# A change to a kernel

A Trainium2 kernel in raw Bass. Each change is traced through the code before it is run; then its result is given, and at the end why.

## The inputs

From the reference program:

~~~python
D_MODEL = 1024
BATCH = 1
SEQ = 512
DEPTH = 2
N_MEM = 256
EPS = 1e-6
MLA_HEADS = 8
MLA_Q_RANK = 384
MLA_KV_RANK = 256
MLA_NOPE = 64
MLA_ROPE = 32
MLA_V = 64
ROPE_BASE = 10000.0
Q_BLOCK = 128
HG_HEADS = 4
HG_KEY = 128
HG_VAL = 128
HG_CHUNK = 64
HG_KW = HG_HEADS * HG_KEY
HG_VW = HG_HEADS * HG_VAL
GM_GROUPS = 4
GM_GROUP_CH = 128
GM_CHUNK = 128
GM_WIDTH = GM_GROUPS * GM_GROUP_CH
X_HEADS = 4
X_HEAD_DIM = D_MODEL // X_HEADS
D_FF = -(-8 * D_MODEL // (3 * 256)) * 256
IN_SIZES = (MLA_Q_RANK, MLA_KV_RANK, MLA_ROPE,
            HG_KW, HG_KW, HG_VW, HG_VW,
            2 * GM_WIDTH,
            3 * D_MODEL)
IN_WIDTH = sum(IN_SIZES)
kernel_name = "hybrid_mla_hgrn2_gmlp_block"
_drawn_inputs = setup_inputs
def setup_inputs(seed: int = 0) -> dict:
    key = jax.random.key(seed)
    ks = iter(jax.random.split(key, 40))
    f32 = jnp.float32
    def w(shape, fan_in):
        return jax.random.normal(next(ks), shape, f32) * fan_in ** -0.5
    def gain(shape):
        return 1.0 + 0.05 * jax.random.normal(next(ks), shape, f32)
    L = DEPTH
    x = jax.random.normal(next(ks), (BATCH, SEQ, D_MODEL), f32)
    mem = jax.random.normal(next(ks), (BATCH, N_MEM, D_MODEL), f32)
    offset = jax.random.randint(next(ks), (BATCH, 1), 0, 1024, dtype=jnp.int32)
    positions = offset + jnp.arange(SEQ, dtype=jnp.int32)[None, :]
    return {
        "x": x, "mem": mem, "positions": positions,
        "mix_norm": gain((L, D_MODEL)),
        "w_in": w((L, D_MODEL, IN_WIDTH), D_MODEL),
        "mla_q_norm": gain((L, MLA_Q_RANK)),
        "mla_w_uq": w((L, MLA_Q_RANK, MLA_HEADS * (MLA_NOPE + MLA_ROPE)), MLA_Q_RANK),
        "mla_kv_norm": gain((L, MLA_KV_RANK)),
        "mla_w_ukv": w((L, MLA_KV_RANK, MLA_HEADS * (MLA_NOPE + MLA_V)), MLA_KV_RANK),
        "hg_lower_bounds": 0.5 * jax.random.normal(next(ks), (L, HG_KW), f32),
        "hg_head_norm": gain((L, HG_VAL)),
        "gm_ln_g": gain((L, GM_WIDTH)),
        "gm_ln_b": 0.02 * jax.random.normal(next(ks), (L, GM_WIDTH), f32),
        "gm_w_s": w((L, GM_GROUPS, GM_CHUNK, GM_CHUNK), GM_CHUNK),
        "gm_b_s": 1.0 + 0.02 * jax.random.normal(next(ks), (L, GM_GROUPS, GM_CHUNK), f32),
        "w_branch_a": w((L, MLA_HEADS * MLA_V, D_MODEL), MLA_HEADS * MLA_V),
        "w_branch_b": w((L, HG_VW, D_MODEL), HG_VW),
        "w_branch_c": w((L, GM_WIDTH, D_MODEL), GM_WIDTH),
        "w_mix_out": w((L, D_MODEL, D_MODEL), D_MODEL),
        "xa_norm": gain((L, D_MODEL)),
        "mem_norm": gain((L, D_MODEL)),
        "xa_w_q": w((L, D_MODEL, D_MODEL), D_MODEL),
        "xa_w_kv": w((L, D_MODEL, 2 * D_MODEL), D_MODEL),
        "xa_w_o": w((L, D_MODEL, D_MODEL), D_MODEL),
        "ffn_norm": gain((L, D_MODEL)),
        "ffn_w_in": w((L, D_MODEL, 2 * D_FF), D_MODEL),
        "ffn_w_out": w((L, D_FF, D_MODEL), D_FF),
        "final_norm": gain((D_MODEL,)),
    }
def setup_inputs(seed=0):
    import zlib
    import numpy as np
    out = dict(_drawn_inputs(seed))
    spreads = {}
    factors = {'mla_q_norm': 8.0,
     'mla_kv_norm': 6.441,
     'hg_lower_bounds': 12.187,
     'gm_ln_g': 3.35,
     'gm_ln_b': 8.0,
     'gm_b_s': 6.175,
     'xa_norm': 8.0,
     'mem_norm': 5.479}
    for name, (base, spread) in spreads.items():
        noise = np.random.default_rng([zlib.crc32(name.encode()), seed]).standard_normal(out[name].shape)
        drawn = base * np.exp(spread * noise) if base else spread * noise
        out[name] = __import__('jax').numpy.asarray(drawn.astype(out[name].dtype))
    for name, factor in factors.items():
        out[name] = (out[name] * factor).astype(out[name].dtype)
    return out
~~~

## The kernel

This version passes the check below. Parts that the changes do not touch are left out, as marked.

~~~python
from contextlib import ExitStack
import numpy as np
import concourse.bass as bass
from concourse import mybir
F32 = mybir.dt.float32
F32R = mybir.dt.float32r
BF16 = mybir.dt.bfloat16
I32 = mybir.dt.int32
ALU = mybir.AluOpType
ACT = mybir.ActivationFunctionType
AX = mybir.AxisListType
P = 128
DM, T, L, NM = 1024, 512, 2, 256
EPS = 1e-6
# ... lines 15 to 21 stand in the diff
FT = FF // P
O_CQ, O_CKV = 0, QR
# ... lines 24 to 35 left out
for _n, _k, _l in VECS:
    VROW[_n], VCUR[_n], VN[_n] = _r, _c, _k
# ... lines 38 to 48 stand in the diff
def constants():
    c = np.zeros((P, CCOLS), np.float32)
    i = np.arange(P)
    c[:, C_ID:C_ID + P] = np.eye(P)
    half = ROPE // 2
    c[:, C_TRI:C_TRI + P] = i[:, None] <= i[None, :]
# ... lines 55 to 69 stand in the diff
    return c
PART_OF = [(3,), (0, 1), (2,)]
# ... lines 72 to 74 left out
def key_blocks(blocks):
    return [(kb, [i for i in blocks if i >= kb]) for kb in range(max(blocks) + 1)]
# ... lines 77 to 94 stand in the diff
    for s in range(PARTS):
        now, f = (f[:3], f[3:]) if s < 4 else (f[:2], f[2:])
# ... lines 97 to 115 left out
UNITS = [s[1:] for s in PLAN if s[0] == "u"]
UNIT_AT = {s: n for n, s in enumerate(UNITS)}
NU = len(UNITS)
FO_KT = [8, 8, 6]
# ... lines 120 to 122 left out
NS, NR = 4, 3
LEFT_OUT = UNIT_AT[("y_b", 3)]
PLACE = [n + (n >= LEFT_OUT) for n in range(NU)]
# ... lines 126 to 152 left out
def build(nc, a, out, known):
    counted = {"mark": {}, "base": {}, "total": {}, "bank": {}, "last": {}}
    mark, base, total, bank_of, last_reader = (known.get(k, {}) for k in ("mark", "base", "total", "bank", "last"))
    phase = ["before"]
    count = {}
    with ExitStack() as ctx:
        sems = {}
        def sem(name):
            if name not in sems:
                sems[name] = ctx.enter_context(nc.semaphore(name))
            return sems[name]
        for e in ("tensor", "vector", "scalar", "gpsimd"):
            sem(e + "_done")
        def did(engine, *step):
            count[engine] = count.get(engine, 0) + 1
            counted["mark"][step] = (engine, phase[0], count[engine])
            return sem(engine + "_done"), 1
        def after(l, *step):
            engine, of, n = mark.get(step, ("tensor", "before", 1))
            s = sem(engine + "_done")
            if of == "before":
                return s, n
            b, t = base.get(engine, 1), total.get(engine, 1)
            if of == "after":
                return s, b + L * t + n
            if phase[0] == "after":
                return s, b + (L - 1) * t + n
            return s, l * t + (b + n)
        def own(l, engine):
            n = count.get(engine, 0)
            s = sem(engine + "_done")
            if phase[0] == "before":
                return s, n
            b, t = base.get(engine, 1), total.get(engine, 1)
            return (s, l * t + (b + n)) if phase[0] == "layer" else (s, b + L * t + n)
# ... lines 188 to 205 left out
        TILE = 2048
        start = (nc.sbuf_base + 31) // 32 * 32
        def at(name, tile, shape, dt=F32):
            return nc.alloc_sbuf_tensor_at(name, shape, dt, offset=start + int(tile * TILE))
        xT = at("xT", 0, [P, KT, T])
        hH = at("hH", 8, [P, KT, T], F32R)
        hL = at("hL", 16, [P, KT, T], F32R)
# ... lines 213 to 219 stand in the diff
        ident = at("ident", 51.75, [P, P])
        ones = at("ones", 52, [P, P])
# ... lines 222 to 224 left out
        vecs = at("vecs", 53, [P, P])
        cur = at("cur", 53.25, [P, 80])
# ... lines 227 to 233 stand in the diff
        rmt = at("rmt", 53.5625 + 96 / TILE, [P, TT])
        gms = at("gms", 53.5, [P, 4, TT])
        B0 = 53.625
        acc = at("acc", B0, [P, 8, T])
        RA, RB, RC = B0 + 8, B0 + 16, B0 + 24
        gate = at("gate", RC, [P, 2, T])
# ... lines 240 to 246 left out
        W = RC + 8
        rh = at("rh", W + 24.75, [P, T])
        gv = at("gv", B0, [P, TT, T])
        gu = at("gu", B0 + 4, [P, 4, T])
        gwT = at("gwT", RB + 4, [P, 4, P])
        gsum = at("gsum", RB + 5, [P, T])
        gws = at("gws", RB + 6, [P, 4, P])
        gbs = at("gbs", RB + 7, [P, 4, P])
        gcH = at("gcH", RA, [P, 4, T], F32R)
        gcL = at("gcL", RA + 4, [P, 4, T], F32R)
        hkq = at("hkq", W, [P, 2, 2, T])
# ... lines 258 to 276 stand in the diff
        cqH = at("cqH", W + 6, [P, 3, T], F32R)
        cqL = at("cqL", W + 9, [P, 3, T], F32R)
# ... lines 279 to 296 left out
        mt = at("mt", W + 16, [P, 2, DM])
# ... lines 298 to 305 left out
        xqH = at("xqH", RA, [P, KT, T], F32R)
        xqL = at("xqL", RC, [P, KT, T], F32R)
        xoH = at("xoH", W, [P, KT, T], F32R)
        xoL = at("xoL", RA, [P, KT, T], F32R)
        xp = at("xp", B0, [P, 2, 4, NM])
# ... lines 311 to 320 stand in the diff
        otok = at("otok", W, [P, TT, DM])
        PS = ctx.enter_context(nc.psum_tensor("PS", [P, 8, 512], F32))
        def bank(*step):
            return PS[:, bank_of.get(step, 0), :]
# ... lines 325 to 332 left out
        def source(l, name, j):
            def cols(w, lo, n, k0=0, kt=None):
                rows_ = w.shape[1] if kt is None else kt * P
# ... lines 336 to 434 left out
        def _(pe):
# ... lines 436 to 438 left out
            def take(l, step, reader, keep=False):
                b = 7 if keep else turn[0] % 7
                turn[0] += not keep
                if fresh[b]:
                    pe.wait_ge(*before(l, *last_reader.get(b, ("x0", 0))))
                elif readers[b]:
                    pe.wait_ge(*after(l, *readers[b]))
                fresh[b] = False
                readers[b] = reader
                counted["bank"][step] = b
                return PS[:, b, :]
# ... lines 450 to 465 left out
            def unit(l, name, j, begin=False):
# ... lines 467 to 548 left out
                elif name == "mix":
                    key = (lambda k: ("mg_lo", k)) if j == 0 else None
                    ins = product(take(l, me, ("ev", name, j)), tile(mgH), tile(mgL), key=key)
                elif name == "xk":
                    key = (lambda k: ("m_lo", k)) if j == 0 else None
                    ins = product(take(l, me, ("ev", name, j))[:, 0:NM], tile(mH), tile(mL), key=key)
# ... lines 555 to 565 left out
                elif name == "xo":
                    key = (lambda k: ("xo_lo", k)) if j == 0 else None
                    ins = in_two(tile(xoH), tile(xoL), key) if j < 2 else product(take(l, me, ("ev", name, j)), tile(xoH), tile(xoL), key=key)
                else:
# ... lines 570 to 573 left out
                    key = (lambda k: ("f_lo", k + sum(FO_KT[:third]))) if m_ == 0 else None
                    ins = product(fo_bank[0], tile(fH), tile(fL), first=(third == 0), last=(third == 2),
                                  key=key, k0=sum(FO_KT[:third]))
# ... lines 577 to 579 left out
            with pe.Fori(0, L) as l:
# ... lines 581 to 583 left out
                for step in PLAN:
# ... lines 585 to 612 left out
                    elif kind == "gm_sum":
                        o = take(l, ("gm_sum",), ("gb", 3))
                        pe.wait_ge(*after(l, "gwT", 3))
                        nc.tensor.matmul(o, ones[:], gwT[:].rearrange("p g t -> p (g t)"), start=True, stop=True).then_inc(*did("tensor", "gm_sum"))
                    elif kind == "gm_mix":
                        for g in range(4):
                            o = take(l, ("gm_mix", g), ("gm_b", g))
                            if g == 0:
                                pe.wait_ge(*after(l, "gm_n", TT - 1))
# ... lines 622 to 689 stand in the diff
                        o = take(l, ("hg_norm", h), ("o_t", h))
                        pe.wait_ge(*after(l, "o_n", h))
                        for i in range(TT):
                            ins = nc.tensor.transpose(o[:, i * P:(i + 1) * P], onrm[:, i * P:(i + 1) * P], ident[:])
                        ins.then_inc(*did("tensor", "hg_norm", h))
# ... lines 695 to 710 left out
                    elif kind == "mla_s":
                        s = step[1]
                        quad, blocks = part(s)
                        if s % 3 == 0:
                            ready = [("q_roped", quad), ("ev", "qn", 2 * quad + 1), ("ev", "kn", 2 * quad + 1)]
# ... lines 716 to 836 left out
        def _(act):
            starts("scalar")
            act.dma_start(ident[:], a["consts"][:, C_ID:C_ID + P]).then_inc(sem("ident_in"), 16)
# ... lines 840 to 842 left out
                act.dma_start(t, a["consts"][:, c0:c0 + t.shape[-1]]).then_inc(sem("tables_in"), 16)
# ... lines 844 to 864 left out
            def split(l, n):
                act.wait_ge(*raw_in(l, n))
                if PLACE[n] >= NS:
                    nm, j = UNITS[user(PLACE[n] - NS)]
# ... lines 869 to 884 left out
            with act.Fori(0, L) as l:
# ... lines 886 to 897 left out
                act.dma_start(gws[:], a["gm_w_s"][bass.ds(l, 1)].rearrange("o g t s -> t (o g) s")).then_inc(sem("gws_in"), 16)
                act.dma_start(gbs[:].rearrange("p g t -> p (g t)"),
                              a["gm_b_s"].rearrange("l g t -> l (g t)")[bass.ds(l, 1), :].broadcast_to([P, T]))\
# ... lines 901 to 907 stand in the diff
                        name, j = step[1:]
# ... lines 909 to 912 left out
                        if name == "gu":
                            act.wait_ge(*after(l, "sc", name, j))
                            nc.scalar.activation(gu[:, j, :], gu[:, j, :], ACT.Gelu).then_inc(*did("scalar", "ev", name, j))
# ... lines 916 to 941 left out
                        elif name in ("cq", "ckv"):
                            act.wait_ge(*after(l, "sc", name, j))
                            src = cq[j][:] if name == "cq" else ckv[:, j, :]
# ... lines 945 to 991 left out
                    elif kind == "lb":
                        act.wait_ge(*after(l, "lb_shift"))
                        nc.scalar.activation(lbw[:, 1, :], lbw[:, 0, :], ACT.Exp).then_inc(*did("scalar", "lb_exp"))
# ... lines 995 to 998 left out
                        act.wait_ge(*own(l, "scalar"))
# ... lines 1000 to 1008 stand in the diff
                        nc.scalar.activation(hk[:, h % 2, :], t3[:], ACT.Exp, scale=-1.0).then_inc(*did("scalar", "k_exp", h))
                        act.wait_ge(*after(l, "f_t", h))
                        nc.scalar.activation(t0[:], t2[:], ACT.Abs, bias=lbc[:, 3, h:h + 1]).then_inc(*did("scalar", "d_abs", h))
                        act.wait_ge(*own(l, "scalar"))
                        nc.scalar.activation(t0[:], t0[:], ACT.Exp, scale=-1.0).then_inc(*did("scalar", "d_exp", h))
                        act.wait_ge(*own(l, "scalar"))
                        nc.scalar.activation(t1[:], t0[:], ACT.Ln, bias=1.0).then_inc(*did("scalar", "d_ln", h))
                    elif kind == "gm_mean":
                        act.wait_ge(*after(l, "gm_mean"))
                        for i in range(TT):
                            nc.scalar.activation(gsum[:], gv[:, i, :], ACT.Square, bias=gms[:, 1, i:i + 1], accum_out=gms[:, 2, i:i + 1])\
                                .then_inc(*did("scalar", "gm_sq", i))
                            act.wait_ge(*own(l, "scalar"))
                        nc.scalar.activation(gms[:, 3, :], gms[:, 2, :], ACT.Sqrt, scale=1.0 / 512, bias=EPS).then_inc(*did("scalar", "gm_std"))
                    elif kind == "gm_mix":
# ... lines 1024 to 1047 stand in the diff
                        if h or half:
                            act.wait_ge(*after(l, "hg_state", *((h, 0) if half else (h - 1, 1))))
                        nc.scalar.activation(suft[:].rearrange("p i c -> p (i c)"), bank("hg_suft", h, half)[:, 0:2 * P], ACT.Copy)\
                            .then_inc(*did("scalar", "suft", h, half))
                    elif kind == "hg_out" and step[2] == 1:
                        h = step[1]
                        act.wait_ge(*after(l, "hg_out", h, 1))
# ... lines 1055 to 1082 left out
                    elif kind == "mla_s":
# ... lines 1084 to 1088 left out
                        for hh in range(4):
                            for c, i in enumerate(blocks):
                                r, x = slice(c * P, (c + i + 1) * P), hh * len(blocks) + c
                                nc.scalar.activation(mp[:, s % 2, hh, r], bank("mla_s", s, hh)[:, r], ACT.Exp,
                                                     scale=float(NOPE + ROPE) ** -0.5, bias=ssm[:, s % 2, 1, x:x + 1],
# ... lines 1094 to 1103 left out
                    elif kind == "mla_v":
                        s = step[1]
                        act.wait_ge(*after(l, "mla_v", s))
                        dst, src = heads_of(oaH, s), bank("mla_v", s)
# ... lines 1108 to 1117 left out
                    elif kind == "mem":
                        for k in range(KT):
                            act.wait_ge(*after(l, "m_t", k // 2))
                            nc.scalar.activation(mH[:, k, :], bank("m_t", k // 2)[:, (k % 2) * NM:(k % 2 + 1) * NM], ACT.Copy,
                                                 scale=col("mem_norm", k)).then_inc(*did("scalar", "m_hi", k))
# ... lines 1123 to 1153 left out
                act.wait_ge(*after(None, "ev", "fo", kt) if kt >= KT // 2 else (sem("mix_h_ready"), L * KT + kt + 1))
# ... lines 1155 to 1171 left out
        def _(dve):
# ... lines 1173 to 1212 left out
            def normed(l, me, dst, src, scale):
                V.tensor_tensor(dst, src, scale, ALU.mult).then_inc(*did("vector", *me))
            def low(l, dst, src, hi, waits, *step):
                dve.wait_ge(*after(l, *waits))
                V.tensor_tensor(dst, src, hi.bitcast(F32), ALU.subtract).then_inc(*did("vector", *step))
            def angle_op(k):
# ... lines 1219 to 1240 stand in the diff
                    V.tensor_tensor(weights_of(n, wL, NS, 1), weights_of(n, raw, NR, 1), weights_of(n, wH, NS, 1).bitcast(F32), ALU.subtract)
                V.tensor_tensor(weights_of(n, wL, NS), weights_of(n, raw, NR), weights_of(n, wH, NS).bitcast(F32), ALU.subtract)\
                    .then_inc(sem("weights_low"), 1)
            with dve.Fori(0, L) as l:
# ... lines 1245 to 1257 left out
                for step in READERS_PLAN:
# ... lines 1259 to 1266 left out
                    elif kind == "lb":
# ... lines 1268 to 1298 left out
                        for rnd, (src, dst) in enumerate(((lbw[:, 6], lbv[:, 2, :]), (lbv[:, 0, :], lbv[:, 1, :]))):
# ... lines 1300 to 1314 left out
                            V.tensor_tensor(dst, lbw[:, 2], lbw[:, 5], ALU.add).then_inc(*did("vector", "lb_log", rnd))
                        dve.wait_ge(*own(l, "vector"))
                        V.tensor_scalar(lbv[:, 3, :], lbv[:, 2, :], -1.0, None, ALU.mult).then_inc(*did("vector", "lb_neg"))
                        dve.wait_ge(*own(l, "vector"))
                        for q in range(4):
                            V.tensor_copy(lbc[:, q, :], lbv[:, q, bass.ds(l * 4, 4)]).then_inc(*did("vector", "lbc", q))
                    elif kind == "angle":
# ... lines 1322 to 1333 stand in the diff
                        for g in range(4):
                            V.tensor_tensor(gwT[:, g, :], bank("gm_ws")[:, g * P:(g + 1) * P], tri[:], ALU.mult)\
# ... lines 1336 to 1352 left out
                            V.scalar_tensor_tensor(out=gbs[:, g, :], in0=bank("gm_sum")[:, g * P:(g + 1) * P], scalar=col("gm_ln_b", g),
                                                   in1=gbs[:, g, :], op0=ALU.mult, op1=ALU.add).then_inc(*did("vector", "gb", g))
# ... lines 1355 to 1365 left out
                    elif kind == "f_1":
# ... lines 1367 to 1374 left out
                        V.tensor_scalar(t2[:], t2[:], lbc[:, 1, h:h + 1], None, ALU.add).then_inc(*did("vector", "f_t", h))
                    elif kind == "f_3":
                        h = step[1]
                        dve.wait_ge(*after(l, "k_exp", h))
                        V.tensor_scalar(hk[:, h % 2, :], hk[:, h % 2, :], lbc[:, 0, h:h + 1], None, ALU.mult).then_inc(*did("vector", "hk", h))
# ... lines 1380 to 1431 stand in the diff
                        dve.wait_ge(*after(l, "o_std", h))
                        V.reciprocal(osum, osum).then_inc(*did("vector", "o_r", h))
                        dve.wait_ge(*own(l, "vector"))
                        V.tensor_tensor(onrm[:].rearrange("p (i v) -> p i v", i=TT), bank("hg_out", h).rearrange("p (i v) -> p i v", i=TT),
                                        osum.rearrange("p (i o) -> p i o", o=1).broadcast_to([P, TT, P]), ALU.mult).then_inc(*did("vector", "o_n", h))
# ... lines 1437 to 1440 left out
                        V.scalar_tensor_tensor(out=onrm[:], in0=bank("hg_norm", h), scalar=col("hg_head_norm"), in1=hsg[:, h % 2, :],
                                               op0=ALU.mult, op1=ALU.mult).then_inc(*did("vector", "o_t", h))
# ... lines 1443 to 1457 left out
                    elif kind in ("kr_rot", "q_rot"):
                        if kind == "kr_rot":
                            src, dst, done = krt[:], kro[:], ("kr_roped",)
                        else:
                            src, dst, done = qt[:, step[1], :], qr[:, step[1], :], ("q_roped", step[1])
# ... lines 1463 to 1671 left out
~~~

## The check

Each version is built for the chip and then run in the instruction-level simulator with its race detector on. The run must end, and the outputs must be finite and agree with the reference within bounds. A version can fail by a data race, a semaphore race, a deadlock, NaN or inf, wrong values, a read of memory that it has not written, or a refusal by the build. The simulator fills memory that was never written with NaN and refuses most reads of bytes that still belong to an earlier tile.

## Change 1, to the kernel above

~~~diff
--- before.py
+++ after.py
@@ -15,7 +15,7 @@
 KT = DM // P
 TT = T // P
 QR, KVR, NOPE, ROPE, VD, HA = 384, 256, 64, 32, 64, 8
-HG, CH = 4, 64
+HG, CH = 4, 32
 NCH = T // CH
 XH, XD = 4, 256
 FF = 2816
@@ -38,11 +38,11 @@
     _r += _k * _l
     _c += _k
 VROWS, VCOLS = _r, _c
-LEVELS = [32, 16, 8, 4, 2, 1]
+LEVELS = [16, 8, 4, 2, 1]
 NL = len(LEVELS)
 CUM, SUF = NL, NL + 1
 C_ID, C_TRI, C_IDB, C_NEGB, C_SEG = 0, P, 2 * P, 5 * P // 2, 3 * P
-C_MASK = C_SEG + (NL + 2) * CH
+C_MASK = C_SEG
 C_FREQ = C_MASK + (NL + 1) * CH
 CCOLS = C_FREQ + 2
 TABLES = 4
@@ -55,15 +55,10 @@
     for c0, v in ((C_IDB, np.eye(P)), (C_NEGB, np.where(i[None, :] > i[:, None], NEG, 0.0))):
         halves = (v.astype(np.float32).view(np.uint32) >> 16).astype(np.uint16)
         c[:, c0:c0 + P // 2] = halves.view(np.float32)
-    s, t = i[:, None] % CH, np.arange(CH)[None, :]
+    ms, mt = i[:, None] % CH, np.arange(CH)[None, :]
     for n, h in enumerate(LEVELS):
-        same = s // (2 * h) == t // (2 * h)
-        up_s, up_t = (s // h) % 2 == 1, (t // h) % 2 == 1
-        c[:, C_SEG + n * CH:C_SEG + (n + 1) * CH] = same & ((up_t & up_s & (s <= t)) | (~up_t & ~up_s & (s > t)))
-        c[:, C_MASK + n * CH:C_MASK + (n + 1) * CH] = same & ~up_s & up_t
-    c[:, C_SEG + CUM * CH:C_SEG + (CUM + 1) * CH] = s <= t
-    c[:, C_SEG + SUF * CH:C_SEG + (SUF + 1) * CH] = s > t
-    c[:, C_MASK + NL * CH:C_MASK + (NL + 1) * CH] = s == t
+        c[:, C_MASK + n * CH:C_MASK + (n + 1) * CH] = (ms // (2 * h) == mt // (2 * h)) & ((ms // h) % 2 == 0) & ((mt // h) % 2 == 1)
+    c[:, C_MASK + NL * CH:C_MASK + (NL + 1) * CH] = ms == mt
     freq = (10000.0 ** (-np.arange(0, ROPE, 2) / ROPE)).astype(np.float32)
     c[:, C_FREQ] = freq[i % half]
     c[:, C_FREQ + 1] = np.where(i % ROPE < half, -1.0, 1.0)
@@ -77,18 +72,17 @@
 def plan():
     u = lambda name, j=0: ("u", name, j)
     p = [("lb",), u("gv", 0), u("gv", 1), ("sqs_last",), u("gv", 2), u("gv", 3), ("norm", "mix"), u("hf", 0), ("spread",), ("angle", 0), ("gm_mean",), ("gm_ws",)]
-    p += [u("gu", 0), ("f_1", 0), ("gm_var",), u("gu", 1), ("gm_sum",), ("f_2", 0), u("gu", 2), ("f_3", 0), ("angle", 1), u("gu", 3), ("f_4", 0), ("angle", 2)]
-    p += [("gm_mix",), u("hq", 0), ("angle", 3), u("hg", 0), u("hi", 0), ("angle", 4), u("hi", 1), u("hi", 2), ("sin",), ("hg_lf", 0), u("hi", 3), u("gate_c", 0), ("hg_exp", 0, 0)]
+    p += [u("gu", 0), ("f_1", 0), ("gm_var",), u("gu", 1), ("gm_sum",), ("f_2", 0), u("gu", 2), ("f_3", 0), u("gu", 3), ("hg_b", 0), ("gm_mix",), u("hq", 0)]
+    p += [("angle", 1), u("hg", 0), ("hg_m", 0), u("hi", 0), u("hi", 1), u("hi", 2), ("sin",), u("hi", 3)]
     for h in range(HG):
         n = h + 1
         more = n < HG
         nxt = [u("hf", n), u("hq", n), u("hg", n)] if more else [u("cq", 0), u("cq", 1), u("cq", 2)]
-        p += ([("hg_lf", h), u("gate_c", 2 * h), ("hg_out", h - 1, 1), ("hg_exp", h, 0), u("y_c", 2 * h), ("hg_rs", h - 1), nxt[0]] if h else
-              [nxt[0], u("y_c", 2 * h)])
-        p += [("hg_attn", h, 0), u("gate_c", 2 * h + 1), ("hg_state", h, 0)] + ([("f_1", n)] if more else [])
-        p += ([("hg_norm", h - 1)] if h else []) + [u("y_c", 2 * h + 1)] + ([("hg_ob", h - 1)] if h else []) + [("hg_exp", h, 1)]
-        p += [nxt[1], ("hg_out", h, 0)] + ([("f_2", n)] if more else []) + [("hg_attn", h, 1)] + ([("f_3", n), ("f_4", n)] if more else [])
-        p += [nxt[2], ("hg_state", h, 1)] + ([] if more else [u("gate_b", 0), ("hg_out", h, 1)])
+        p += [u("gate_c", 2 * h)] + ([("hg_out", h - 1, 1), ("hg_m", h), u("y_c", 2 * h), ("hg_rs", h - 1), nxt[0]] if h else [u("y_c", 2 * h), nxt[0]])
+        p += [("hg_attn", h, 0), u("gate_c", 2 * h + 1), ("hg_state", h, 0)] + ([("hg_norm", h - 1)] if h else []) + [("hg_attn", h, 1)]
+        p += ([("f_1", n)] if more else []) + [nxt[1], u("y_c", 2 * h + 1), ("hg_out", h, 0)]
+        p += ([("f_2", n)] if more else []) + ([("hg_ob", h - 1)] if h else []) + [nxt[2], ("hg_state", h, 1)]
+        p += [("f_3", n), ("hg_b", n)] if more else [u("gate_b", 0), ("hg_out", h, 1)]
     p += [("cq_split",), u("ckv", 0), ("norm_q",), ("hg_rs", HG - 1), u("ckv", 1), u("kr"), u("qr"), ("norm_kv",), ("hg_norm", HG - 1)]
     p += [("kr_rot",), u("qn", 0), ("rkv",), ("q_rot", 0), ("hg_ob", HG - 1), ("q_rot", 1), u("kn"), u("v"), u("qn", 1), u("gate_b", 1)]
     f = [x for h in range(8) for x in (u("y_b", h), u("gate_b", h + 2) if h < 6 else u("gate_a", h - 6))]
@@ -213,7 +207,6 @@
         raw = at("raw", 24, [P, NR, 1024])
         wH = at("wH", 30, [P, NS, 1024], F32R)
         wL = at("wL", 38, [P, NS, 1024], F32R)
-        segM = at("segM", 46, [P, (NL + 2) * CH], F32R)
         mask = at("mask", 48, [P, NL + 1, CH])
         cosT = at("cosT", 49.75, [P, T])
         sinT = at("sinT", 50.75, [P, T])
@@ -227,7 +220,7 @@
         lbv = at("lbv", 53.25 + 320 / TILE, [P, 4, L * 4])
         lbc = at("lbc", 53.25 + 448 / TILE, [P, 4, 4])
         smx = at("smx", 53.5, [P, 2, 4, 4])
-        eb = at("eb", 53.5625, [P, 2, 4])
+        eb = at("eb", 53.5 + 64 / TILE, [P, 2, 8])
         columns = at("columns", 53.5625 + 32 / TILE, [P, 16])
         rkt, mst, rft, freq = columns[:, 0:4], columns[:, 4:8], columns[:, 8:12], columns[:, 12:14]
         osum = rft
@@ -258,19 +251,19 @@
         hk, hq = hkq[:, :, 0, :], hkq[:, :, 1, :]
         hsg = at("hsg", W + 4, [P, 2, T])
         hvt = [at("hvt" + str(i), place, [P, HG * P]) for i, place in enumerate((W + 6, W + 7, RC + 6, RC + 7))]
-        hlf = at("hlf", W + 8, [P, NCH, 2, CH], F32R)
-        lfS = [at("lfS0", W + 10, [P, NCH // 2, P], F32R), at("lfS1", 47, [P, NCH // 2, P], F32R)]
+        gsums = at("gsums", 47, [P, T])
+        restart = at("restart", W + 18, [P, T])
         t0 = at("t0", W + 11, [P, T])
         t1 = at("t1", W + 12, [P, T])
         t2 = at("t2", W + 13, [P, T])
         t3 = at("t3", W + 14, [P, T])
-        dec = at("dec", W + 15, [P, NL + 2, 4, CH])
-        st = at("st", W + 19, [P, NCH, P])
+        dec = [at("dec" + str(i), place, [P, T]) for i, place in enumerate((W + 15, W + 16, W + 17, 46, W + 8, W + 9, W + 10))]
+        st = at("st", W + 19, [P, 8, P])
         suft = at("suft", W + 21, [P, 2, P])
-        attn = at("attn", W + 21.5, [P, 2, CH])
-        mprod = at("mprod", W + 23, [P, NL + 1, CH])
+        attn = at("attn", W + 21.5, [P, 2, 2, CH])
+        mprod = at("mprod", W + 23, [P, 2, NL + 1, CH])
         onrm = at("onrm", W + 22, [P, T])
-        qcum = at("qcum", RC + 2, [P, 2, 2, P])
+        qcum = at("qcum", W + 23.75, [P, 2, 2, P])
         obH = at("obH", RB, [P, 4, T], F32R)
         obL = at("obL", RB + 4, [P, 4, T], F32R)
         cq = [at("cq" + str(k), W + place, [P, T]) for k, place in enumerate((0, 1, 4))]
@@ -311,10 +304,9 @@
         xptH = at("xptH", B0 + 4, [P, 2, 2, T], F32R)
         fH = at("fH", B0, [P, FT, T], F32R)
         fL = at("fL", W, [P, FT, T], F32R)
-        seg = at("seg", W + 19, [P, (NL + 2) * CH])
         pos = at("pos", W + 22, [P, T], I32)
-        ang = at("ang", W + 23, [P, T])
-        red, kk = (at("red0", W + 15, [P, T]), at("red1", W + 16, [P, T])), at("turns", W + 21, [P, T])
+        ang = at("ang", RA + 5, [P, T])
+        red, kk = at("red", RA + 6, [P, T]), at("turns", W + 21, [P, T])
         rows = at("rows", W, [P, P])
         lbw = at("lbw", W + 0.25, [P, 8, L * 4])
         xin = at("xin", RA, [P, TT, DM])
@@ -622,68 +614,56 @@
                             for i in range(TT):
                                 ins = nc.tensor.matmul(o[:, i * P:(i + 1) * P], gv[:, i, g * P:(g + 1) * P], gwT[:, g, :], start=True, stop=True)
                             ins.then_inc(*did("tensor", "gm_mix", g))
-                    elif kind == "hg_lf":
-                        h = step[1]
-                        pe.wait_ge(*after(l, "lfL", h))
-                        for half in range(2):
-                            o = take(l, ("hg_lf", h, half), ("lfS", h, half))
-                            for c in range(4):
-                                ins = nc.tensor.transpose(o[:, c * P:(c + 1) * P], hlf[:, 4 * half + c].rearrange("p two t -> p (two t)").bitcast(F32), ident[:])
-                            ins.then_inc(*did("tensor", "hg_lf", h, half))
-                    elif kind == "hg_exp":
-                        h, half = step[1:]
-                        pe.wait_ge(sem("tables_in"), 16 * TABLES)
-                        if half == 0:
-                            pe.wait_ge(*after(l, "lfS", h, 1))
-                        if h == 0 and half == 0:
-                            pe.wait_ge(*after(l, "segM"))
-                        for c in range(4):
-                            o = take(l, ("hg_exp", h, half, c), ("dec", h, half, c))
-                            nc.tensor.matmul(o, lfS[half][:, c, :], segM[:], start=True, stop=True).then_inc(*did("tensor", "hg_exp", h, half, c))
                     elif kind == "hg_attn":
                         h, half = step[1:]
                         o = take(l, ("hg_suft", h, half), ("suft", h, half))
-                        pe.wait_ge(*after(l, "dec_k", h, half))
+                        if half == 0:
+                            pe.wait_ge(*after(l, "dec_k", h))
                         for i in range(2):
-                            ins = nc.tensor.transpose(o[:, i * P:(i + 1) * P], dec[:, SUF, 2 * i:2 * i + 2, :].rearrange("p c t -> p (c t)"), ident[:])
+                            ins = nc.tensor.transpose(o[:, i * P:(i + 1) * P], dec[SUF][:, (2 * half + i) * P:(2 * half + i + 1) * P], ident[:])
                         ins.then_inc(*did("tensor", "hg_suft", h, half))
-                        pe.wait_ge(*after(l, "dec_all", h, half))
+                        if half == 0:
+                            pe.wait_ge(*after(l, "dec_all", h))
+                        o = take(l, ("hg_attn", h, half), ("attn_m", h, half))
                         for i in range(2):
-                            o = take(l, ("hg_attn", h, half, i), ("attn_m", h, half, i))
                             for n in range(NL + 1):
-                                for e in range(2):
-                                    c = 2 * i + e
-                                    tok = slice((4 * half + c) * CH, (4 * half + c + 1) * CH)
-                                    k_, q_ = (dec[:, n, c, :], dec[:, n, c, :]) if n < NL else (hk[:, h % 2, tok], hq[:, h % 2, tok])
-                                    ins = nc.tensor.matmul(o[e * CH:(e + 1) * CH, n * CH:(n + 1) * CH], k_, q_, start=True, stop=True)
-                            ins.then_inc(*did("tensor", "hg_attn", h, half, i))
+                                for c in range(4):
+                                    tok = slice(half * T // 2 + (4 * i + c) * CH, half * T // 2 + (4 * i + c + 1) * CH)
+                                    k_ = dec[n][:, tok] if n < NL - 1 else hk[:, h % 2, tok]
+                                    q_ = dec[n][:, tok] if n < NL else hq[:, h % 2, tok]
+                                    col0 = (i * (NL + 1) + n) * CH
+                                    ins = nc.tensor.matmul(o[c * CH:(c + 1) * CH, col0:col0 + CH], k_, q_, start=True, stop=True)
+                        ins.then_inc(*did("tensor", "hg_attn", h, half))
                     elif kind == "hg_state":
                         h, half = step[1:]
-                        o = [take(l, ("hg_state", h, half, q), ("st", h, half)) for q in range(2)]
+                        o = [take(l, ("hg_state", h, half, q), ("st", h, half)) for q in range(4)]
                         if h == half == 0:
                             pe.wait_ge(*after(l, "hi_ev", TT - 1))
                         pe.wait_ge(*after(l, "suft", h, half))
-                        for c in range(4):
-                            i, q = c // 2, slice((c % 2) * CH, (c % 2 + 1) * CH)
-                            ins = nc.tensor.matmul(o[c % 2][:, i * P:(i + 1) * P], suft[q, i, :], hvt[2 * half + i][q, h * P:(h + 1) * P],
+                        for c in range(8):
+                            i, q = c // 4, slice((c % 4) * CH, (c % 4 + 1) * CH)
+                            ins = nc.tensor.matmul(o[c % 4][:, i * P:(i + 1) * P], suft[q, i, :], hvt[2 * half + i][q, h * P:(h + 1) * P],
                                                    start=True, stop=True)
                         ins.then_inc(*did("tensor", "hg_state", h, half))
                     elif kind == "hg_out":
                         h, half = step[1:]
                         if half == 0:
                             ob_bank = take(l, ("hg_out", h), ("o_n", h), keep=True)
+                        ready = [("st", h, half), ("attn", h, half)]
+                        pe.wait_ge(*after(l, *max(ready, key=lambda x: mark.get(x, (0, 0, 0))[2])))
                         for i in range(2):
                             ii = 2 * half + i
-                            pe.wait_ge(*after(l, "attn", h, half, i))
-                            if i == 0:
-                                pe.wait_ge(*after(l, "st", h, half))
-                            rows_ = [slice(c * CH, (c + 1) * CH) for c in range(2)]
-                            for c, r in enumerate(rows_):
-                                if 2 * ii + c:
-                                    nc.tensor.matmul(ob_bank[r, ii * P:(ii + 1) * P], qcum[:, half, i, r], st[:, 2 * ii + c, :], start=True, stop=False)
-                            for c, r in enumerate(rows_):
-                                ins = nc.tensor.matmul(ob_bank[r, ii * P:(ii + 1) * P], attn[r, i, :], hvt[ii][r, h * P:(h + 1) * P],
-                                                       start=(2 * ii + c == 0), stop=True)
+                            for c in range(4):
+                                if 4 * ii + c:
+                                    r = slice(c * CH, (c + 1) * CH)
+                                    nc.tensor.matmul(ob_bank[r, ii * P:(ii + 1) * P], qcum[:, half, i, r], st[:, (4 * ii + c) % 8, :],
+                                                     start=(i == 0 or 4 * ii + c == 4), stop=False, skip_group_check=True)
+                        for i in range(2):
+                            ii = 2 * half + i
+                            for c in range(4):
+                                r = slice(c * CH, (c + 1) * CH)
+                                ins = nc.tensor.matmul(ob_bank[r, ii * P:(ii + 1) * P], attn[r, half, i, :], hvt[ii][r, h * P:(h + 1) * P],
+                                                       start=False, stop=True, skip_group_check=True)
                         ins.then_inc(*did("tensor", "hg_out", h, half))
                     elif kind == "hg_norm":
                         h = step[1]
@@ -901,7 +881,6 @@
                     .then_inc(sem("gbs_in"), 16)
                 act.dma_start(mask[:].rearrange("p n t -> p (n t)"), a["consts"][:, C_MASK:C_MASK + (NL + 1) * CH]).then_inc(sem("mask_in"), 16)
                 act.dma_start(pos[:], a["positions"].broadcast_to([P, T])).then_inc(sem("pos_in"), 16)
-                act.dma_start(seg[:], a["consts"][:, C_SEG:C_SEG + (NL + 2) * CH]).then_inc(sem("seg_in"), 16)
                 for step in READERS_PLAN:
                     kind = step[0]
                     if kind == "u":
@@ -1000,9 +979,11 @@
                         for k in (2, 3):
                             nc.scalar.activation(lbw[:, k, :], lbw[:, k, :], ACT.Ln).then_inc(*did("scalar", "lb_ln1", k))
                     elif kind == "sin":
-                        act.wait_ge(*after(l, "angle", 17))
-                        nc.scalar.activation(sinT[:], red[0][:], ACT.Sin, scale=freq[:, 1:2]).then_inc(*did("scalar", "sin"))
-                        nc.scalar.activation(cosT[:], red[1][:], ACT.Sin).then_inc(*did("scalar", "cos"))
+                        act.wait_ge(*after(l, "angle", 8))
+                        nc.scalar.activation(sinT[:], red[:], ACT.Sin, scale=freq[:, 1:2]).then_inc(*did("scalar", "sin"))
+                        nc.scalar.activation(cosT[:], red[:], ACT.Sin, scale=0.5).then_inc(*did("scalar", "sin_half"))
+                        act.wait_ge(*own(l, "scalar"))
+                        nc.scalar.activation(cosT[:], cosT[:], ACT.Square).then_inc(*did("scalar", "cos"))
                     elif kind == "f_2":
                         h = step[1]
                         act.wait_ge(*after(l, "f_sp", h))
@@ -1024,24 +1005,13 @@
                         for g in range(4):
                             act.wait_ge(*after(l, "gc", g))
                             nc.scalar.activation(gcH[:, g, :], gu[:, g, :], ACT.Copy).then_inc(*did("scalar", "gc_hi", g))
-                    elif kind == "hg_lf":
-                        h = step[1]
-                        for half in range(2):
-                            act.wait_ge(*after(l, "hg_lf", h, half))
-                            nc.scalar.activation(lfS[half][:].rearrange("p c k -> p (c k)"), bank("hg_lf", h, half), ACT.Copy)\
-                                .then_inc(*did("scalar", "lfS", h, half))
-                    elif kind == "f_4":
-                        h = step[1]
-                        act.wait_ge(*after(l, "lf", h))
-                        if h:
-                            act.wait_ge(*after(l, "hg_lf", h - 1, 1))
-                        nc.scalar.activation(hlf[:, :, 0, :], t0[:].rearrange("p (c t) -> p c t", t=CH), ACT.Copy).then_inc(*did("scalar", "lfH", h))
-                    elif kind == "hg_exp":
-                        h, half = step[1:]
-                        for c in range(4):
-                            act.wait_ge(*after(l, "hg_exp", h, half, c))
-                            nc.scalar.activation(dec[:, :, c, :], bank("hg_exp", h, half, c).rearrange("p (n t) -> p n t", t=CH), ACT.Exp)\
-                                .then_inc(*did("scalar", "dec", h, half, c))
+                    elif kind == "hg_b":
+                        h = step[1]
+                        for n in (SUF, 0, 1, 2, 3):
+                            act.wait_ge(*after(l, "sums", h, n))
+                            nc.scalar.activation(dec[n][:], dec[n][:], ACT.Exp).then_inc(*did("scalar", "dec", h, n))
+                        for n, src in ((NL - 1, t0), (CUM, gsums)):
+                            nc.scalar.activation(dec[n][:], src[:], ACT.Exp).then_inc(*did("scalar", "dec", h, n))
                     elif kind == "hg_attn":
                         h, half = step[1:]
                         act.wait_ge(*after(l, "hg_suft", h, half))
@@ -1219,22 +1189,22 @@
                 x_ = ang[:]
                 if k < 2:
                     return V.tensor_copy(x_, pos[:]) if k == 0 else V.tensor_scalar(x_, x_, freq[:, 0:1], None, ALU.mult)
-                q, k = divmod(k - 2, 8)
-                red_, turns = red[q][:], kk[:]
+                k -= 2
+                red_, turns = red[:], kk[:]
                 two_pi = 2 * np.pi
                 c1 = 6.28125
                 c2 = float(np.float32(round((two_pi - c1) * 2 ** 20) / 2 ** 20))
                 c3 = two_pi - c1 - c2
                 if k == 0:
-                    return V.tensor_scalar(turns, x_, 1.0 / two_pi, 0.25 * q, ALU.mult, ALU.add)
+                    return V.tensor_scalar(turns, x_, 1.0 / two_pi, None, ALU.mult)
                 if k in (1, 2):
                     return V.tensor_scalar(turns, turns, 1.5 * 2 ** 23, None, ALU.add if k == 1 else ALU.subtract)
                 if k in (3, 4, 5):
                     return V.scalar_tensor_tensor(out=red_, in0=turns, scalar=-(c1, c2, c3)[k - 3], in1=x_ if k == 3 else red_,
                                                   op0=ALU.mult, op1=ALU.add)
                 if k == 6:
-                    return V.tensor_scalar(red_, red_, q * float(np.pi / 2), 3.1415925, ALU.add, ALU.min)
-                return V.tensor_scalar(red_, red_, -3.1415925, None, ALU.max)
+                    return V.tensor_scalar(red_, red_, 3.1415925, -3.1415925, ALU.min, ALU.max)
+                raise ValueError(k)
             def weight_low(l, n):
                 dve.wait_ge(*after(l, "hi", n))
                 if UNITS[n][0] in ("qn", "kn"):
@@ -1322,12 +1292,12 @@
                         if step[1] == 0:
                             dve.wait_ge(sem("tables_in"), 16 * TABLES)
                             dve.wait_ge(sem("pos_in"), l * 16 + 16)
-                        for k in range(4 * step[1], min(4 * step[1] + 4, 18)):
+                        for k in range(5 * step[1], min(5 * step[1] + 5, 9)):
                             dve.wait_ge(*own(l, "vector"))
                             angle_op(k).then_inc(*did("vector", "angle", k))
                     elif kind == "sin":
-                        dve.wait_ge(sem("seg_in"), l * 16 + 16)
-                        V.tensor_copy(segM[:], seg[:]).then_inc(*did("vector", "segM"))
+                        dve.wait_ge(*after(l, "cos"))
+                        V.tensor_scalar(cosT[:], cosT[:], -2.0, 1.0, ALU.mult, ALU.add).then_inc(*did("vector", "cos"))
                     elif kind == "gm_ws":
                         dve.wait_ge(sem("tables_in"), 16 * TABLES)
                         dve.wait_ge(*after(l, "gm_ws"))
@@ -1380,52 +1350,71 @@
                         dve.wait_ge(*after(l, "d_ln", h))
                         V.scalar_tensor_tensor(out=t0[:], in0=t2[:], scalar=lbc[:, 2, h:h + 1], in1=t1[:], op0=ALU.max, op1=ALU.add)\
                             .then_inc(*did("vector", "lf", h))
-                    elif kind == "f_4":
-                        h = step[1]
-                        low(l, hlf[:, :, 1, :], t0[:].rearrange("p (c t) -> p c t", t=CH), hlf[:, :, 0, :], ("lfH", h), "lfL", h)
-                    elif kind == "hg_exp":
-                        h, half = step[1:]
-                        dve.wait_ge(*after(l, "dec", h, half, 3))
-                        dve.wait_ge(*after(l, "hk", h))
-                        V.tensor_copy(eb[:, half, :], dec[:, CUM, :, CH - 1]).then_inc(*did("vector", "eb", h, half))
-                        tok = slice(4 * half * CH, 4 * (half + 1) * CH)
-                        q_, k_ = (t[:, h % 2, tok] for t in (hq, hk))
-                        flat = lambda n: dec[:, n].rearrange("p c t -> p (c t)")
-                        V.tensor_tensor(flat(SUF), flat(SUF), k_, ALU.mult).then_inc(*did("vector", "dec_k", h, half))
-                        for n, w in enumerate(LEVELS):
-                            d = flat(n).rearrange("p (b two w) -> p b two w", two=2, w=w)
-                            kq = bass.AP(hkq, (h % 2) * 2 * T + 4 * half * CH, [[4 * T, P], [2 * w, 4 * CH // (2 * w)], [T + w, 2], [1, w]])
-                            V.tensor_tensor(d, d, kq, ALU.mult).then_inc(*did("vector", "dec_l", h, half, n))
-                        dve.wait_ge(*after(l, "eb", h, half))
-                        V.tensor_tensor(qcum[:, half].rearrange("p i t -> p (i t)"), flat(CUM), q_, ALU.mult).then_inc(*did("vector", "dec_all", h, half))
+                    elif kind == "hg_b":
+                        h = step[1]
+                        chunks = lambda t: t[:].rearrange("p (c t) -> p c t", t=CH)
+                        if h == 0:
+                            V.memset(restart[:], 1.0).then_inc(*did("vector", "ones"))
+                            dve.wait_ge(*own(l, "vector"))
+                            V.memset(chunks(restart)[:, :, 0:1], 0.0).then_inc(*did("vector", "restart"))
+                        else:
+                            dve.wait_ge(*after(l, "dec", h - 1, CUM))
+                        dve.wait_ge(*own(l, "vector"))
+                        V.tensor_tensor_scan(gsums[:], restart[:], t0[:], 0.0, ALU.mult, ALU.add).then_inc(*did("vector", "gsums", h))
+                        dve.wait_ge(*own(l, "vector"))
+                        V.tensor_tensor(chunks(dec[SUF]), chunks(gsums)[:, :, CH - 1:CH].broadcast_to([P, NCH, CH]), chunks(gsums), ALU.subtract)\
+                            .then_inc(*did("vector", "sums", h, SUF))
+                        for n, w in enumerate(LEVELS[:-1]):
+                            d, g = (x[:].rearrange("p (b two w) -> p b two w", two=2, w=w) for x in (dec[n], gsums))
+                            middle = g[:, :, 0, w - 1:w].broadcast_to([P, T // (2 * w), w])
+                            V.tensor_tensor(d[:, :, 0, :], middle, g[:, :, 0, :], ALU.subtract).then_inc(*did("vector", "sums_0", h, n))
+                            V.tensor_tensor(d[:, :, 1, :], g[:, :, 1, :], middle, ALU.subtract).then_inc(*did("vector", "sums", h, n))
+                    elif kind == "hg_m":
+                        h = step[1]
+                        q_, k_ = (t[:, h % 2, :] for t in (hq, hk))
+                        dve.wait_ge(*after(l, "dec", h, SUF))
+                        dve.wait_ge(*own(l, "vector"))
+                        V.tensor_tensor(dec[SUF][:], dec[SUF][:], k_, ALU.mult).then_inc(*did("vector", "dec_k", h))
+                        if h == 0:
+                            dve.wait_ge(*after(l, "ev", "hq", h))
+                        for n, w in enumerate(LEVELS[:-1]):
+                            dve.wait_ge(*after(l, "dec", h, n))
+                            d = dec[n][:].rearrange("p (b two w) -> p b two w", two=2, w=w)
+                            kq = bass.AP(hkq, (h % 2) * 2 * T, [[4 * T, P], [2 * w, T // (2 * w)], [T + w, 2], [1, w]])
+                            V.tensor_tensor(d, d, kq, ALU.mult).then_inc(*did("vector", "dec_l", h, n))
+                        dve.wait_ge(*after(l, "dec", h, CUM))
+                        V.tensor_tensor(dec[NL - 1][:], dec[NL - 1][:], q_, ALU.mult).then_inc(*did("vector", "dec_l", h, NL - 1))
+                        V.tensor_copy(eb[:].rearrange("p a c -> p (a c)"), dec[CUM][:].rearrange("p (c t) -> p c t", t=CH)[:, :, CH - 1]).then_inc(*did("vector", "eb", h))
+                        if h:
+                            dve.wait_ge(*after(l, "hg_out", h - 1, 1))
+                        V.tensor_tensor(qcum[:].rearrange("p a i t -> p (a i t)"), dec[CUM][:], q_, ALU.mult).then_inc(*did("vector", "dec_all", h))
                     elif kind == "hg_attn":
                         h, half = step[1:]
-                        if h or half:
-                            dve.wait_ge(*after(l, "hg_out", *((h, 0) if half else (h - 1, 1))))
-                        else:
+                        if h:
+                            dve.wait_ge(*after(l, "hg_out", h - 1, half))
+                        elif half == 0:
                             dve.wait_ge(sem("mask_in"), l * 16 + 16)
-                        for i in range(2):
-                            dve.wait_ge(*after(l, "hg_attn", h, half, i))
-                            dve.wait_ge(*own(l, "vector"))
-                            V.tensor_tensor(mprod[:], mask[:], bank("hg_attn", h, half, i)[:, 0:(NL + 1) * CH].rearrange("p (n t) -> p n t", t=CH),
-                                            ALU.mult).then_inc(*did("vector", "attn_m", h, half, i))
-                            dve.wait_ge(*own(l, "vector"))
-                            V.tensor_reduce(attn[:, i, :], mprod[:].rearrange("p n t -> p t n"), AX.X, ALU.add)\
-                                .then_inc(*did("vector", "attn", h, half, i))
+                        dve.wait_ge(*after(l, "hg_attn", h, half))
+                        dve.wait_ge(*own(l, "vector"))
+                        V.tensor_tensor(mprod[:].rearrange("p i n t -> p i (n t)"), mask[:].rearrange("p (o n) t -> p o (n t)", o=1).broadcast_to([P, 2, (NL + 1) * CH]),
+                                        bank("hg_attn", h, half)[:, 0:2 * (NL + 1) * CH].rearrange("p (i x) -> p i x", i=2), ALU.mult)\
+                            .then_inc(*did("vector", "attn_m", h, half))
+                        dve.wait_ge(*own(l, "vector"))
+                        V.tensor_reduce(attn[:, half], mprod[:].rearrange("p i n t -> p i t n"), AX.X, ALU.add).then_inc(*did("vector", "attn", h, half))
                     elif kind == "hg_state":
                         h, half = step[1:]
                         dve.wait_ge(*after(l, "hg_state", h, half))
-                        for c in range(4):
-                            cc = 4 * half + c
+                        for c in range(8):
+                            cc = 8 * half + c
                             if cc == NCH - 1:
                                 continue
-                            u = bank("hg_state", h, half, c % 2)[:, c // 2 * P:(c // 2 + 1) * P]
-                            nm = ("st", h, half) if (c == 3 or cc == NCH - 2) else ("s", h, cc)
+                            u = bank("hg_state", h, half, c % 4)[:, c // 4 * P:(c // 4 + 1) * P]
+                            nm = ("st", h, half) if (c == 7 or cc == NCH - 2) else ("s", h, cc)
                             if cc == 0:
                                 V.tensor_copy(st[:, 1, :], u).then_inc(*did("vector", *nm))
                             else:
                                 dve.wait_ge(*own(l, "vector"))
-                                V.scalar_tensor_tensor(out=st[:, cc + 1, :], in0=st[:, cc, :], scalar=eb[:, half, c:c + 1], in1=u,
+                                V.scalar_tensor_tensor(out=st[:, (cc + 1) % 8, :], in0=st[:, cc % 8, :], scalar=eb[:, half, c:c + 1], in1=u,
                                                        op0=ALU.mult, op1=ALU.add).then_inc(*did("vector", *nm))
                     elif kind == "hg_rs":
                         h = step[1]
~~~

### Trace

1. Hunks in the diff's order.
 - Constants: CH 64→32, so NCH=16. LEVELS has five entries, NL=5, CUM=5, SUF=6. The segment table goes and C_MASK moves to C_SEG.
 - `plan()`: `hg_lf`, `f_4` and `hg_exp` go; `hg_b` and `hg_m` come; `angle` has two steps.
 - SBUF: segM, hlf, lfS and seg go. `dec` becomes seven [P,T] tiles; gsums, restart, ang, red, eb and qcum are new or moved, and attn and mprod are reshaped.
 - PE: hg_attn, hg_state and hg_out are rewritten for 32-token chunks, with four state banks.
 - ACT: the seg load goes; `sin` also makes a half-angle sine and a square; `hg_b` takes exponentials.
 - DVE: nine angle ops, a cosine fix-up in `sin`, then `hg_b`, `hg_m`, attn and state.

2. Constants. The mask has 6*32=192 columns, 768 bytes at tile 48. Partition i is token i%32 of a chunk, which matches the output rows `o[c * CH:(c + 1) * CH]`. The one remaining load copies `(NL + 1) * CH` columns from C_MASK. These agree.

3. Layout, in 2048-byte tiles from W.
 - dec takes 15, 16, 17, absolute 46, then 8, 9, 10. restart is 18 and st is 19..21.
 - suft is 21..21.5, attn 21.5..21.75, onrm 22..23, mprod 23..23.75 and qcum 23.75..24.75. rh begins at 24.75.
 - eb holds 64 bytes at 53.5+64 bytes. gms holds bytes 0..64, so they do not meet. smx shares eb's bytes, but its use belongs to the later cross-attention steps.
 - ang at RA+5 and red at RA+6 lie inside gcL, which is RA+4..RA+8. This is taken up in step 8.

4. Scan and decays.
 - restart is 0 at each chunk's first token, so `tensor_tensor_scan` gives the in-chunk cumulative sum of t0.
 - For w=16, the first half gets middle minus g and the second half g minus middle, which are the k and q exponents.
 - For w=1 the k factor is 1 and the q factor exp(t0). PE uses raw hk for n=4 and `dec[4]` for q. That matches.
 - The `kq` pattern reads k at offset 0 and q at T+w, within one partition's 4*T row.
 - Does DVE overwrite dec for head h+1 while PE still reads head h? `hg_b` follows `hg_state(h,1)`, whose DVE part waits for PE's mark. By the Trainium skill's tensor engine page, matmuls complete in program order, so hg_attn(h,1) is done by then.

5. State.
 - Half 0 has cc 0..7 writing slots 1..7, then 0. Half 1 starts at cc=8, reading slot 0 and writing slot 1.
 - Could hg_out(h,0) still be reading slot 1? PE issues hg_out(h,0) before hg_state(h,1), and DVE waits for the latter. Closed.
 - The last trip, cc=15, is skipped and the mark `st` sits at cc=14. The four row groups c%4 write four separate banks.

6. hg_out flags, under the PSUM page's rule that `first_mm` clears bank × quadrant.
 - In half 0, chunks 1, 2 and 3 start quadrants 1, 2 and 3, and chunk 4 starts quadrant 0. Chunks 5..7 meet clear bits and overwrite.
 - Chunk 0's attention matmul comes after chunk 4's start, so its bits are clear and it overwrites.
 - Half 1 starts each quadrant again at i=0. Only bits are cleared, so the finished half 0 data stays. Values hold.

7. The `sin` step.
 - ACT: `act.wait_ge(*after(l, "angle", 8))`, then sinT, then cosT as the half-angle sine, an own wait, and Square with `.then_inc(*did("scalar", "cos"))`.
 - DVE: `dve.wait_ge(*after(l, "cos"))`, then `V.tensor_scalar(cosT[:], cosT[:], -2.0, 1.0, ...)` with `.then_inc(*did("vector", "cos"))`.
 - The arithmetic 1-2sin²(x/2) is right. The angle count is right too: 5*0..5 and 5..9 give marks 0..8, and k=8 is the clamp.
 - Which increment does the name `("cos",)` mean? `did` stores `counted["mark"][step] = (engine, phase[0], count[engine])`, where step leaves the engine out. Both calls therefore write the same key.
 - The bodies stand in the order PE, ACT, DVE (`def _(pe)`, `def _(act)`, `def _(dve)`). ACT stores ("scalar","layer",m) and DVE then replaces it with ("vector","layer",n), n being the count of the DVE fix-up itself.
 - `after` reads `known`, the marks counted by an earlier trace, so it returns vector_done and b+n for l=0.
 - DVE's own count before this wait is b+n-1. The n-th increment comes from the instruction behind the wait, and vector_done is raised only by `did("vector", ...)`. DVE therefore waits for an increment that it can make only after the wait.
 - Could the key still name the scalar mark? Only if ACT were traced after DVE, and the printed order is the reverse. The removed `segM` mark had a unique name, so this collision is new with the change.

8. ang, red and gcL. angle 0 does k=0..4 and writes ang at RA+5. angle 1, after `gm_mix`, reads ang at k=5 and writes red at RA+6.
 - gcL slots 1 and 2 are these same bytes. ACT writes gcH in `gm_mix`; the line that writes gcL is left out, as is the making of READERS_PLAN.
 - If gcL is written in `gm_mix` ahead of angle 1, ang is lost and red spoils a slice of gcL, which gives wrong values. If it is written between angle 1 and ACT's `sin`, it could race with the sine's read. Neither is fixed by a printed line, so this stays a possible second fault.

9. Consequences of step 7 in time.
 - `sin` stands after `u("hi", 2)` in layer 0, before the first `hg_attn`.
 - DVE has already passed `hg_m` for head 0, so dec_k and dec_all are raised. It never reaches `attn_m` or any later weight low part, so PE soon stops on weights_low, and ACT soon stops on vector_done.
 - Nothing else raises that semaphore, so every schedule stops.

10. Remaining places, briefly.
 - For h=1..3 `hg_m` has no wait on hq, but the wait on `("dec", h, SUF)` follows ACT's work for `hg_b(h)`, which is placed after `u("hq", h)`; the line that evacuates hq is left out.
 - qcum waits for `hg_out(h-1,1)`, and attn waits for the matching earlier hg_out.

11. Weighing. The self-wait in DVE's `sin` is met in the first layer on every schedule. The gcL overlap depends on hidden lines and would show as wrong values only if the run ended, or as a race only under one placement. The forecast is a hang at `dve.wait_ge(*after(l, "cos"))`.

Verdict before the run: it deadlocks (chance of passing: 3 in 100).

### Result

The version read memory that it had not written, or went out of bounds.

~~~text
RuntimeError: Attempt to read data for sbuf tensor ang_158 (id: 115) accessed memory that's potentially conflicting with
  - gcL_89 (line 203, 
~~~

## Why change 1 failed

Another version passed the same check. Against the failing version:

~~~diff
--- before.py
+++ after.py
@@ -305,8 +305,8 @@
         fH = at("fH", B0, [P, FT, T], F32R)
         fL = at("fL", W, [P, FT, T], F32R)
         pos = at("pos", W + 22, [P, T], I32)
-        ang = at("ang", RA + 5, [P, T])
-        red, kk = at("red", RA + 6, [P, T]), at("turns", W + 21, [P, T])
+        ang = at("ang", RB, [P, T])
+        red, kk = at("red", RB + 1, [P, T]), at("turns", W + 21, [P, T])
         rows = at("rows", W, [P, P])
         lbw = at("lbw", W + 0.25, [P, 8, L * 4])
         xin = at("xin", RA, [P, TT, DM])
@@ -1297,7 +1297,7 @@
                             angle_op(k).then_inc(*did("vector", "angle", k))
                     elif kind == "sin":
                         dve.wait_ge(*after(l, "cos"))
-                        V.tensor_scalar(cosT[:], cosT[:], -2.0, 1.0, ALU.mult, ALU.add).then_inc(*did("vector", "cos"))
+                        V.tensor_scalar(cosT[:], cosT[:], -2.0, 1.0, ALU.mult, ALU.add).then_inc(*did("vector", "cosines"))
                     elif kind == "gm_ws":
                         dve.wait_ge(sem("tables_in"), 16 * TABLES)
                         dve.wait_ge(*after(l, "gm_ws"))
~~~

The message names the pair: a read of `ang` meets `gcL`. `ang = at("ang", RA + 5, [P, T])` lies inside `gcL = at("gcL", RA + 4, [P, 4, T], F32R)`, exactly on its slot 1. `angle` 0 runs k=0..4 and writes `ang`. The plan then has `("gm_mix",)`, and only after it `("angle", 1)`, whose k=5 reads `ang` again through `in1=x_ if k == 3`. Likely `gcL` is filled in `gm_mix`, beside the printed `gcH` writes; its line is left out. The read at k=5 then finds bytes that now belong to `gcL`.

The rule is in the stated check: most reads of bytes that still belong to an earlier tile are refused. In the passing kernel angle steps also followed `gm_mix`, but `ang` stood at `W + 23` and `red` at `W + 15` and `W + 16`, outside `gcL`.

The repair moves `ang` to `RB` and `red` to `RB + 1`, below `gwT` at `RB + 4`. That cures the overlap. On a chip (not run) the angles would come from low parts of `gcL`, and `red` would overwrite slot 2 of `gcL`, so by the code's layout the data would be harmed.

The trace in hindsight. Step 8 found the right bytes and the right k=5 read, but step 11 ranked them below the self-wait and said the overlap would show "as wrong values only if the run ended, or as a race". Two things were unchecked. The check itself says that most reads of bytes that still belong to an earlier tile are refused. And the printed plan puts `("angle", 1)` before `("sin",)`, so on DVE's in-order queue the bad read comes ahead of `dve.wait_ge(*after(l, "cos"))`. A certain hang further down the same queue cannot come before it. Step 9 listed what DVE had passed by `sin` and left `angle` 1 out. Step 8 had the same slip in saying that a `gcL` written ahead of `angle` 1 "gives wrong values": in the simulator the k=5 read is refused before any value is compared.

The second fault of step 7, both engines marking `("cos",)`, is sound by the printed code, though no run reached it. The passing version does not have it: DVE's mark is now `"cosines"`, so the wait names ACT's Square.

To carry over. When a change moves a scratch tile onto a region with another owner, and splits its use around the step that fills that region, list each write and read in queue order; rank faults on one queue by which instruction comes first.
